# A change to a kernel

A Trainium2 kernel in raw Bass. Each change is traced through the code before it is run; then its result is given, and at the end why.

## The inputs

From the reference program:

~~~python
D_MODEL = 1024
BATCH = 1
SEQ = 512
DEPTH = 1
CHUNK = 64
N_MEM = 256
EPS = 1e-6
ROPE_THETA = 10000.0
NEG = -1e30
A_HEADS = 4
A_DK = 64
A_DV = 2 * A_DK
A_QK_W = A_HEADS * 2 * A_DK
A_WIDTH = A_HEADS * A_DV
Q_BLOCK = 128
B_HEADS = 8
B_DH = 64
B_WIDTH = B_HEADS * B_DH
B_LEFT_CHUNKS = 8
B_MAX_REL = 256
X_HEADS = 4
X_DH = D_MODEL // X_HEADS
D_FF = -(-(8 * D_MODEL) // (3 * 256)) * 256
OFF_QA = 0
OFF_KA = OFF_QA + A_QK_W
OFF_VA = OFF_KA + A_QK_W
OFF_QB = OFF_VA + A_WIDTH
OFF_KB = OFF_QB + B_WIDTH
OFF_VB = OFF_KB + B_WIDTH
OFF_GA = OFF_VB + B_WIDTH
OFF_GB = OFF_GA + D_MODEL
IN_COLS = OFF_GB + D_MODEL
GRID_W = 64
CTX_LEN = 256
D_HYENA = 512
D_GLA = D_MODEL - D_HYENA
GLA_HEADS = 4
GLA_DK = D_GLA // 2
GLA_DV = D_GLA
GLA_HEAD_DK = GLA_DK // GLA_HEADS
GLA_HEAD_DV = GLA_DV // GLA_HEADS
GATE_RANK = 16
GATE_NORMALIZER = 16.0
GLA_CHUNK = 64
SHORT_CONV = 3
FILTER_EMB = 33
FILTER_BANDS = (FILTER_EMB - 1) // 2
FILTER_HIDDEN = 64
FAST_DECAY_PCT = 0.3
def setup_inputs(seed=0):
    out = dict(first_inputs(seed))
    for name, value in second_inputs(seed + 1).items():
        if name != "x":
            out[name + "_2"] = value
    return out
def setup_inputs(seed=0):
    import zlib
    import numpy as np
    out = dict(_drawn_inputs(seed))
    spreads = {}
    factors = {'lam_k1': 3.595,
     'lam_q2': 3.807,
     'rel_bias': 8.0,
     'norm_cross_g': 8.0,
     'norm_mem_g': 6.595,
     'ctx_2': 3.68,
     'c_ctx_2': 4.791,
     'conv_b_2': 3.777,
     'gk_b_fwd_2': 8.0,
     'gk_w_bwd_2': 3.787,
     'gk_b_bwd_2': 8.0,
     'gla_norm_2': 8.0,
     'norm_ffn_g': 5.65,
     'norm_mlp_2': 3.799}
    for name, (base, spread) in spreads.items():
        noise = np.random.default_rng([zlib.crc32(name.encode()), seed]).standard_normal(out[name].shape)
        drawn = base * np.exp(spread * noise) if base else spread * noise
        out[name] = __import__('jax').numpy.asarray(drawn.astype(out[name].dtype))
    for name, factor in factors.items():
        out[name] = (out[name] * factor).astype(out[name].dtype)
    return out
~~~

## The kernel

This version passes the check below. Parts that the changes do not touch are left out, as marked.

~~~python
from contextlib import ExitStack
import concourse.bass as bass
import numpy as np
from concourse import mybir
ALU = mybir.AluOpType
ACT = mybir.ActivationFunctionType
AX = mybir.AxisListType
F32 = mybir.dt.float32
F32R = mybir.dt.float32r
P = 128
D = 1024
DT = D // P
S = 512
ST = S // P
MEM = 256
EPS = 1e-6
# ... lines 17 to 19 left out
A_HEADS, A_DK = 4, 64
B_HEADS, B_DH = 8, 64
# ... lines 22 to 26 left out
MAX_REL = 256
REL = 2 * MAX_REL + 1
# ... lines 29 to 40 left out
SLOTS = 3
SLAB_KT = 8
VEC_ROWS = [("norm_mix_g", 8), ("norm_cross_g", 8), ("norm_mem_g", 8), ("norm_ffn_g", 8),
# ... lines 44 to 51 left out
VECS = _at
VEC_SPLIT = VEC_AT["b_ada_2"]
class Stage:
    def __init__(self, name, n, kt, source, unroll=3):
        self.name, self.n, self.kt, self.source, self.unroll, self.base = name, n, kt, source, unroll, 0
class Pos:
    def __init__(self, stage, it, j, lo):
        self.it, self.j, self.lo = it, j, lo
        self.pair = it * (stage.unroll // 2) + (lo + j) // 2
        self.i = it * stage.unroll + (lo + j)
        b = stage.base + lo + j
        self.slot = b % SLOTS
        self.turn = it * (stage.unroll // SLOTS) + b // SLOTS
        self.u = self.i + stage.base
def each_unit(eng, stage, body, lo=0, hi=None):
    hi = stage.n if hi is None else hi
    k = stage.unroll
    start = lo
    if stage.base + lo < SLOTS:
        for j in range(k):
            body(Pos(stage, 0, j, lo))
        start = lo + k
    n = (hi - start) // k
    if n >= 2:
        with eng.Fori(0, n, 1) as it:
            for j in range(k):
                body(Pos(stage, it, j, start))
        start += n * k
    for j in range(hi - start):
        body(Pos(stage, j // k, j % k, start))
class Own:
    def __init__(self, eng, sem):
        self.eng, self.sem, self.n, self.at = eng, sem, 0, 0
    def mark(self, ins):
        ins.then_inc(self.sem, 1)
        self.n += 1
    def settle(self):
        self.eng.wait_ge(self.sem, self.at + self.n)
    def step(self, ins):
        self.mark(ins)
        self.settle()
    def group(self, first, index, per):
        self.at, self.n = index * per + first, 0
    def leave(self, total):
        self.at, self.n = 0, total
def build(nc, t, out):
    ctx = ExitStack()
    with ctx:
        top = [16512]
        def place(name, shape, dt=F32, at=None):
            size = int(np.prod(shape[1:])) * 4
            if at is None:
                at = top[0]
# ... lines 105 to 107 left out
        def sem(name):
            return ctx.enter_context(nc.semaphore(name))
# ... lines 110 to 114 left out
        hH = place("hH", [P, DT, S], F32R)
        hL = place("hL", [P, DT, S], F32R)
# ... lines 117 to 119 left out
        tmp = [place(f"tmp{i}", [P, S]) for i in range(4)]
        ident = place("ident", [P, P])
        ones = place("ones", [P, P])
        swap = place("swap", [P, P])
        anti = place("anti", [P, P])
        vec = place("vec", [P, VECS])
        cS = place("cS", [P, DT, 2])
        cR = place("cR", [P, DT, 4], F32R)
        mod = place("mod", [P, 48, 2])
# ... lines 129 to 136 left out
        def z(name, kb, shape, dt=F32):
            return place(name, shape, dt, at=Z + int(kb * 1024))
# ... lines 139 to 146 left out
        gates = z("gates", 48, [P, 2 * DT, S])
        tok = z("tok", 48, [P, ST, D])
        rope = z("rope", 64, [P, 2, S])
        vecload = z("vecload", 68, [P, 2, P])
        bias_t = z("bias_t", 80, [P, B_HEADS, S])
        rows = [z(f"rows{i}", 96 + 2 * i, [4, S]) for i in range(4)]
        mod_rows = z("mod_rows", 96, [48, 4, P])
        hankel = z("hankel", 0, [P, B_HEADS, S])
        rel_ext = z("rel_ext", 16, [B_HEADS, 768])
        attT = [hz(f"attT{i}", 8 * i, [P, ST, S]) for i in range(2)]
        pA = [hz(f"pA{i}", 16 + 4 * i, [P, 2, S]) for i in range(2)]
        pB = [hz(f"pB{i}", 16 + 2 * i, [P, S]) for i in range(4)]
# ... lines 159 to 164 stand in the diff
        kc = z("kc", 48, [P, DT, MEM])
        vc = z("vc", 56, [P, 2, D])
        qc = z("qc", 64, [P, DT, S])
        oH = z("oH", 0, [P, DT, S], F32R)
# ... lines 169 to 174 left out
        ctxT = z("ctxT", 96, [P, DT, MEM])
        rc = z("rc", 88, [P, MEM])
        acc2 = z("acc2", 89, [P, S])
        r2 = z("r2", 91, [P, S])
        hy = z("hy", 0, [P, 12, S])
# ... lines 180 to 187 left out
        cH = z("cH", 65, [P, DT, MEM], F32R)
        cL = z("cL", 73, [P, DT, MEM], F32R)
# ... lines 190 to 234 left out
        ps = ctx.enter_context(nc.psum_tensor("ps", [P, 8, S], F32))
        def bank(i, n=S, m=P):
            return ps[0:m, i, 0:n]
# ... lines 238 to 291 left out
        for s_ in stages:
            s_.base = total
            total += s_.n
        st = {s_.name: s_ for s_ in stages}
# ... lines 296 to 300 left out
        unit_done = sem("unit_done")
        bank_free = sem("bank_free")
        res = {n: sem("res_" + n) for n in
               ("rope", "up", "out", "co", "gu", "dn2", "wo", "m1", "m2_3")}
        tok_in, const_in, vec_in, lam_in, rope_in, rel_in = (
            sem(n) for n in ("tok_in", "const_in", "vec_in", "lam_in", "rope_in", "rel_in"))
        vec_t, vec_ok, x_t, x_sq, x_c, x_acc, stat_sum, stat_v, stat_r = (
            sem(n) for n in ("vec_t", "vec_ok", "x_t", "x_sq", "x_c", "x_acc", "stat_sum",
                             "stat_v", "stat_r"))
        silu_c, rel_ok, rel_out, rel_back, rel_mm, bias_ok = (
            sem(n) for n in ("silu_c", "rel_ok", "rel_out", "rel_back", "rel_mm", "bias_ok"))
        rot_done, roped, v_turned, v_kept, sig_done = (
            sem(n) for n in ("rot_done", "roped", "v_turned", "v_kept", "sig_done"))
        cond_ok, mod_in, mod_mm, lam_exp, lam_ok = (
            sem(n) for n in ("cond_ok", "mod_in", "mod_mm", "lam_exp", "lam_ok"))
        row_out = [sem(f"row_out{i}") for i in range(4)]
        scored, maxed, exped, normed, turned, kept, pv_done, pv_out = (
            {k: sem(f"{k}_{n}") for k in "abc"} for n in
            ("scored", "maxed", "exped", "normed", "turned", "kept", "pv_done", "pv_out"))
        head_sq, head_mm, head_v, head_r = (sem(n) for n in ("head_sq", "head_mm", "head_v", "head_r"))
# ... lines 321 to 326 stand in the diff
        kend_mm, kend_kept, state_mm, state_ok, fb_mm, att_ok, o_mm, o_sq = (
            sem(n) for n in ("kend_mm", "kend_kept", "state_mm", "state_ok", "fb_mm", "att_ok", "o_mm", "o_sq"))
        gh_mm, gh_v, gh_r, gh_y = (sem("gla_head_" + n) for n in ("mm", "v", "r", "y"))
        f_mm, f_arg, f_sin, f_out = (sem("filt_" + n) for n in ("mm", "arg", "sin", "out"))
        ab_done, ab_sq, ab_h, ab_l, nrm_mm, nrm_v, nrm_r = (
            sem(n) for n in ("ab_done", "ab_sq", "ab_h", "ab_l", "nrm_mm", "nrm_v", "nrm_r"))
        w_ok, wt_mm, wt_h, wt_l, y_t, y_h, y_l, yt_mm, y2_ok = (
            sem(n) for n in ("w_ok", "wt_mm", "wt_h", "wt_l", "y_t", "y_h", "y_l", "yt_mm", "y2_ok"))
        fin_h, fin_t, fin_c, fin_out = (sem(n) for n in ("fin_h", "fin_t", "fin_c", "fin_out"))
# ... lines 336 to 339 left out
        def vcol(name, i=0):
            c = VEC_AT[name]
            if isinstance(i, int):
                return vec[:, c + i:c + i + 1]
            return vec[:, c:c + 8][:, bass.ds(i, 1)]
        ATT = {"a": (A_HEADS * ST, 2, 3), "b": (B_HEADS * ST, 3, 4), "c": (X_HEADS * ST, 3, 4)}
# ... lines 346 to 357 stand in the diff
                        sp.wait_ge(low_done, pos.u - (SLOTS - 1))
                    dst = wide(raw[pos.slot]) if stage.name == "ada" else raw[pos.slot][:, 0:stage.kt, 0:width(stage)]
                    sp.dma_start(dst, stage.source(pos)).then_inc(slab_in[pos.slot], 16)
                each_unit(sp, stage, load, lo, hi)
            for name in ("rope", "va", "qkb", "vb", "gate"):
                stream(st[name])
            sp.wait_ge(const_in, CONSTS_IN)
            for d, name in enumerate(("gk_w_fwd_2", "gk_w_bwd_2")):
                sp.dma_start(gate_w[d * RANK:(d + 1) * RANK, d, :], t[name][0]).then_inc(gate_in, 16)
# ... lines 367 to 402 left out
        def _(pool):
# ... lines 404 to 412 left out
            def low(stage):
                n = width(stage)
                def one(pos):
                    pool.wait_ge(high_done, pos.u + 1)
                    pool.tensor_tensor(WL[pos.slot][:, 0:stage.kt, 0:n], raw[pos.slot][:, 0:stage.kt, 0:n],
                                       WH[pos.slot][:, 0:stage.kt, 0:n].bitcast(F32),
                                       ALU.subtract).then_inc(low_done, 1)
                each_unit(pool, stage, one)
            for stage in stages:
                low(stage)
# ... lines 423 to 428 stand in the diff
                src = t[name]
# ... lines 430 to 436 stand in the diff
            def high(s_, slot, turn, result=None, value=None):
                act.wait_ge(slab_in[slot], turn * 16 + 16)
                if value is not None:
                    act.wait_ge(result or unit_done, value)
                n = width(s_)
                act.activation(WH[slot][:, 0:s_.kt, 0:n], raw[slot][:, 0:s_.kt, 0:n],
                               ACT.Copy).then_inc(high_done, 1)
            def follow(stage, after=None, result=None, lo=0):
                def inner(pos):
                    high(stage, pos.slot, pos.turn + 1, result, pos.u + 1)
                    if after:
                        after(pos)
                inside = max(lo, stage.n - SLOTS)
                if inside > lo and stage.n > SLOTS:
                    each_unit(act, stage, inner, lo, inside)
                for i in range(max(inside, lo), stage.n):
                    pos = Pos(stage, i // stage.unroll, i % stage.unroll, 0)
                    high_at(stage.base + i + SLOTS, result)
                    if after:
                        after(pos)
# ... lines 457 to 472 stand in the diff
            def finish(stat_name):
                stat(stat_name, r)
                for k in range(DT):
                    act.wait_ge(fin_t, k + 1)
                    act.activation(final[:, :, k * P:(k + 1) * P],
                                   bank(3 + k % 2).rearrange("p (t c) -> p t c", c=P), ACT.Copy).then_inc(fin_c, 1)
            for u in range(SLOTS):
                high(st["rope"], u, 0)
            prep(ST, 0, x)
            act.wait_ge(vec_ok, 1)
            act.activation(cS[:, :, 0], vec[:, VEC_AT["c_2"]:VEC_AT["c_2"] + DT], ACT.Silu).then_inc(silu_c, 1)
            act.activation(cS[:, :, 1], vec[:, VEC_AT["c_ctx_2"]:VEC_AT["c_ctx_2"] + DT], ACT.Silu).then_inc(silu_c, 1)
# ... lines 485 to 490 stand in the diff
                    act.wait_ge(v_turned, n0 + i + 1)
                    act.activation(dst[:, 0:tt, i * P:(i + 1) * P],
                                   bank(5 + (n0 + i) % 2, tt * P).rearrange("p (t c) -> p t c", c=P),
                                   ACT.Copy).then_inc(v_kept, 1)
                return one
            def values(stage, dst, n0, tt=ST):
                one = keep_v(dst, n0, stage, tt)
# ... lines 498 to 508 left out
            def ada_step(i):
                high_at(st["ada"].base + i + SLOTS)
                if i % 4 == 3:
                    b = i // 4
                    if b >= 4:
                        act.wait_ge(row_out[b % 4], 16 * (b // 4))
                    act.activation(rows[b % 4][:], bank(1, S, 4), ACT.Copy).then_inc(bank_free, 4)
                    act.wait_ge(bank_free, st["ada"].base + 4 * b + 4)
                    act.dma_start(mod_dram[:, b * S:(b + 1) * S], rows[b % 4][:]).then_inc(row_out[b % 4], 16)
            def attend(kind):
                items, lag, ahead = ATT[kind]
                comps = 2 if kind == "a" else 1
                for s_ in range(items + lag):
                    if s_ < items:
# ... lines 523 to 525 left out
                        for c in range(comps):
                            j = 2 * (n % 2) + c
                            if kind == "a":
                                src, dst = bank(3 + j, nk), pA[n % 2][:, c, 0:nk]
                                if n >= 2:
                                    act.wait_ge(turned["a"], n - 1)
                                scale = A_DK ** -0.5
                            elif kind == "b":
                                src, dst, scale = pB[n % 4][:, 0:nk], pB[n % 4][:, 0:nk], 1.0
                            else:
                                src, dst, scale = bank(3 + n % 4, nk), pC[n % 4][:, 0:nk], 1.0 / 16
                                if n >= 4:
                                    act.wait_ge(turned["c"], n - 3)
                            k = 2 * (n % 4) + c
# ... lines 540 to 545 stand in the diff
                        kn = keys_of(kind, qt)
                        act.wait_ge(turned[kind], m + 1)
                        if h >= 2:
                            act.wait_ge(pv_done[kind], h - 1)
                        dst = (pcT if kind == "c" else attT)[h % 2]
# ... lines 551 to 558 stand in the diff
                act.wait_ge(row_out[i], 16 * 3)
            act.dma_start(mod_rows[:], mod_dram[:, :].rearrange("c (m p) -> m c p", p=P)).then_inc(mod_in, 16)
# ... lines 561 to 571 stand in the diff
            follow(st["cq"])
            attend("c")
            prep(2, 16, ctxT)
            stat("ctx", rc, MEM)
            follow(st["co"])
            stat("ffn", r)
            def silu(pos):
                if (pos.lo + pos.j) % 2 == 0:
                    act.wait_ge(bank_free, pos.u + 1)
                    act.activation(tmp[pos.slot][:], tmp[pos.slot][:], ACT.Silu).then_inc(silu_done, 1)
# ... lines 582 to 585 left out
            act.activation(r[:], tmp[2][:], ACT.Sqrt).then_inc(stat_r, 1)
            stat("mix2", r2)
            def modulate(n0, n, shift, dh):
                for k in range(DT):
# ... lines 590 to 597 stand in the diff
                act.wait_ge(g_y, g + 1)
                own.step(act.activation(a[:], lg[g % 2][:], ACT.Abs))
                own.step(act.activation(a[:], a[:], ACT.Exp, scale=-1.0))
                act.activation(a[:], a[:], ACT.Ln, bias=ones[:, 0:1]).then_inc(g_ln, 1)
# ... lines 602 to 674 left out
            for i in range(8):
                high_at(st["uu"].base + i + SLOTS)
                if i >= 4:
# ... lines 678 to 680 left out
                    act.activation(YH[:, HT + k, :], tmp[2 * (k % 2) + 1][:], ACT.Copy).then_inc(y_h, 1)
            follow(st["inv"])
            follow(st["wo"])
            stat("mlp2", r)
            modulate(16, S, lambda k: mod[:, 24 + k, 0:1], hH)
            for name in ("m1_0", "m1_1", "m2_0", "m1_2", "m2_1", "m1_3", "m2_2", "m2_3"):
                follow(st[name])
# ... lines 688 to 707 stand in the diff
            def unit(pos, stage, rh, rl, n=S, m=P, extra=None):
                pe.wait_ge(low_done, pos.u + 1)
                if not isinstance(pos.u, int) or pos.u >= SLOTS:
                    pe.wait_ge(bank_free, pos.u - (SLOTS - 1))
                for dst, rh_, rl_, n_ in [(bank(pos.slot, n, m), rh, rl, n)] + ([extra(pos)] if extra else []):
                    k = 0
                    for w, a in ((WH, rh_), (WH, rl_), (WL, rh_)):
                        for q in range(stage.kt):
                            ins = pe.matmul(dst, w[pos.slot][:, q, 0:m], a[:, q, :], start=(k == 0),
                                            stop=(k == 3 * stage.kt - 1))
                            k += 1
                ins.then_inc(unit_done, 1)
            def opening(name, rh, rl, order, ready, group):
# ... lines 721 to 727 stand in the diff
                    for pos in first:
                        for e, (w, a) in enumerate(((WH, rh), (WH, rl), (WL, rh))):
                            ins = pe.matmul(bank(pos.slot), w[pos.slot][:, q, :], a[:, q, :],
                                            start=(c == 0 and e == 0), stop=(c == stage.kt - 1 and e == 2))
                        if c == stage.kt - 1:
                            ins.then_inc(unit_done, 1)
            def after_opening(name, rh, rl, order, ready, group=1):
                opening(name, rh, rl, order, ready, group)
                units(name, rh, rl, S, group)
            def tiles(n0=0, n=DT):
                return [(n0 + k + 1, k) for k in range(n)]
            def units(name, rh, rl, n=S, lo=0, hi=None):
                stage = st[name]
                each_unit(pe, stage, lambda pos: unit(pos, stage, rh, rl, n), lo, hi)
            def finish(stat_name):
                for k in range(DT):
                    pe.wait_ge(fin_h, k + 1)
                    if k >= 2:
                        pe.wait_ge(fin_c, k - 1)
# ... lines 747 to 756 stand in the diff
                for b in range(ST):
                    d = ST - 1 - b
                    ins = pe.matmul(ps[:, 5 + h % 2, b * P:(b + 1) * P], hankel[:, h, d * P:(d + 1) * P],
                                    anti[:], start=(b == 0), stop=True, skip_group_check=True)
# ... lines 761 to 767 stand in the diff
                    if i >= 3:
                        pe.wait_ge(roped, i - 2)
                    pe.matmul(bank(3 + (i - 1) % 2), swap[:], tmp[(i - 1) % 2][:], start=True, stop=True).then_inc(rot_done, 1)
            def turn_v(n0, i, tt=ST, src=None):
                pe.wait_ge(bank_free, n0[0] + i + 1)
# ... lines 773 to 800 left out
            def attend(kind):
                items, lag, _ahead = ATT[kind]
                for s_ in range(items + lag + 1):
                    if s_ < items:
# ... lines 805 to 807 left out
                        if kind == "a":
                            if n >= 2:
                                pe.wait_ge(exped["a"], n - 1)
                            for c in range(2):
                                rows = slice(64 * c, 64 * c + 64)
                                dst = ps[:, 3 + 2 * (n % 2) + c, 0:nk]
# ... lines 814 to 832 left out
                    if 0 <= m < items:
# ... lines 834 to 836 left out
                        src = {"a": lambda c: pA[m % 2][:, 0, c], "b": lambda c: pB[m % 4][:, c],
# ... lines 838 to 841 left out
                    if m >= 1 and m % ST == 0:
# ... lines 843 to 851 left out
                        else:
# ... lines 853 to 860 left out
                            for b in range(ST):
                                ins = pe.matmul(ps[rows, 0, b * P:S], v[:, b, c], attT[h % 2][:, b, b * P:S],
                                                start=(b == 0), stop=True, skip_group_check=True)
                        ins.then_inc(pv_done[kind], 1)
# ... lines 865 to 871 stand in the diff
            attend("b")
# ... lines 873 to 891 stand in the diff
            values("mv", memH, memL, 8, MEM)
            units("cq", hH, hL)
            pe.wait_ge(bank_free, st["co"].base)
# ... lines 895 to 910 left out
            after_opening("hyp", hH, hL, tiles(), md_ok, 2)
# ... lines 912 to 934 left out
            one = with_context("vp")
# ... lines 936 to 1029 left out
            for c in range(HT):
                for tt in range(HT):
                    for j in range(2):
                        src = (tmp[tt][:] if j == 0 else decay[:, tt, :])[:, c * P:(c + 1) * P]
# ... lines 1034 to 1062 left out
            stat("fin2", res["m2_3"], DT)
            finish("fin2")
        @block.vector
        def _(dve):
# ... lines 1067 to 1088 stand in the diff
                stat(stat_name)
                dve.wait_ge(stat_r, stat_no[stat_name] + 1)
                for k in range(DT):
                    if k >= 2:
                        dve.wait_ge(fin_t, k - 1)
# ... lines 1094 to 1119 stand in the diff
            stage = st["rope"]
            for i in range(stage.n + 1):
                if i < stage.n:
                    u = stage.base + i
                    dve.wait_ge(unit_done, u + 1)
                    dve.tensor_tensor(tmp[i % 2][:], bank(u % SLOTS), r[:], ALU.mult).then_inc(bank_free, 1)
# ... lines 1126 to 1133 left out
            def times_r(stage, dst, rr=r, n=S, buffers=None):
                def one(pos):
# ... lines 1136 to 1165 left out
            def attend(kind):
                items, lag, _ahead = ATT[kind]
                for s_ in range(items + 1 + (lag + ST + 3)):
                    if s_ < items:
# ... lines 1170 to 1176 left out
                        elif kind == "b":
                            if n >= 4:
                                dve.wait_ge(turned["b"], n - 3)
                            own.step(dve.tensor_tensor_reduce(
                                out=pB[n % 4][:, 0:nk], in0=bank(3 + n % 4, nk), in1=bias_t[:, h, S - nk:S],
                                scale=float(B_DH) ** -0.5, scalar=-3.0e38, op0=ALU.add, op1=ALU.max,
# ... lines 1183 to 1226 left out
            ins.then_inc(y_ok, 1)
            for h in range(A_HEADS):
                dve.wait_ge(head_mm, h + 1)
                own.step(dve.tensor_scalar(tmp[h][:], bank(3 + h), 1.0 / P, EPS, ALU.mult, ALU.add))
                dve.reciprocal(tmp[h][:], tmp[h][:]).then_inc(head_v, 1)
            for h in range(A_HEADS):
                dve.wait_ge(head_r, h + 1)
                own.step(dve.scalar_tensor_tensor(qA[:, h, :], qA[:, h, :], vcol("subln_g"), tmp[h][:], ALU.mult, ALU.mult))
# ... lines 1235 to 1261 stand in the diff
                    own.step(dve.memset(acc[:], 0.0))
                n0 = own.n
                def one(pos):
                    own.group(n0, pos.i, per)
                    xm = x[:, bass.ds(pos.i, 1), :][:, 0]
                    dve.wait_ge(unit_done, pos.u + 1)
                    if scale is None:
                        dve.tensor_tensor(xm, bank(pos.slot), xm, ALU.add).then_inc(bank_free, 1)
# ... lines 1270 to 1279 left out
                    if g is None:
                        own.settle()
                        dve.tensor_tensor(acc[:], acc[:], tmp[0][:], ALU.add).then_inc(res[done], 1)
                        dve.wait_ge(res[done], pos.i + 1)
# ... lines 1284 to 1286 left out
                    h_, l_ = (y_[:, bass.ds(pos.i, 1), :][:, 0] for y_ in (hH, hL))
                    split(tmp[1][:], h_, l_).then_inc(res[done], 1)
                    dve.wait_ge(res[done], pos.i + 1)
                each_unit(dve, stage, one)
                own.leave(n0 + per * stage.n)
            dve.wait_ge(mod_mm, 1)
            for c in range(2):
                own.step(dve.tensor_tensor(mod[:, :, c], ps[:, 3, c * 48:(c + 1) * 48],
                                           vec[:, VEC_AT["b_ada_2"]:VEC_AT["b_ada_2"] + 48], ALU.add))
                ins = dve.tensor_tensor(mod[:, :, c], ps[:, 3, (2 + c) * 48:(3 + c) * 48], mod[:, :, c], ALU.add)
                if c == 0:
# ... lines 1298 to 1303 stand in the diff
            each_unit(dve, stage, one, 0, 3)
            stat("cross")
            each_unit(dve, stage, one, 3)
            values("mv", 8, rm, MEM)
            dve.wait_ge(stat_r, 3)
# ... lines 1309 to 1315 stand in the diff
                                                  vec[:, VEC_AT[name]:VEC_AT[name] + DT], ALU.add, ALU.mult))
            own.settle()
            c = VEC_AT["norm_final_g"]
            own.step(dve.tensor_tensor(gain[:, 3, :], gain[:, 0, :], vec[:, c:c + DT], ALU.mult))
            dve.wait_ge(stat_r, stat_no["ctx"] + 1)
            residual(st["co"], g="norm_ffn_g", done="co")
            stat("ffn")
            dve.wait_ge(stat_r, stat_no["ffn"] + 1)
            n0 = own.n
            def swiglu(pos):
# ... lines 1326 to 1328 left out
                else:
# ... lines 1330 to 1334 left out
                    h_, l_ = (y_[:, bass.ds(pos.pair, 1), :][:, 0] for y_ in (fH, fL))
# ... lines 1336 to 1352 left out
            def modulate(n0, src, rr, n, which, shift, dh, dl):
                for k in range(DT + 1):
                    if k < DT:
                        if n0 + k >= 3:
                            dve.wait_ge(md_ok, n0 + k - 2)
                        dve.scalar_tensor_tensor(tmp[k % 3][:, 0:n], src[:, k, :], gain[:, which, k:k + 1], rr[:, 0:n],
                                                 ALU.mult, ALU.mult).then_inc(md_t, 1)
                    if k >= 1:
                        q = k - 1
                        dve.wait_ge(md_h, n0 + k)
                        dve.scalar_tensor_tensor(dl[:, q, :], tmp[q % 3][:, 0:n], shift(q), dh[:, q, :].bitcast(F32),
# ... lines 1364 to 1381 stand in the diff
                dve.wait_ge(g_mm, g + 1)
                bias = vcol("gk_b_fwd_2" if g < 2 else "gk_b_bwd_2", g % 2)
                if g >= 2:
                    dve.wait_ge(g_cum, g - 1)
                dve.tensor_scalar(lg[g % 2][:], ps[:, 6:8, :].rearrange("p a b -> p (a b)")[:, 0:S + MEM],
                                  bias, None, ALU.add).then_inc(g_y, 1)
# ... lines 1388 to 1511 left out
            def conv(tile, dst):
                src = hy[:, tile, :]
# ... lines 1514 to 1526 left out
            base = st["sa"].base
# ... lines 1528 to 1541 left out
            base = st["uu"].base
# ... lines 1543 to 1569 left out
            base = st["inv"].base
# ... lines 1571 to 1584 left out
            def hidden(q, n0):
                def one(pos):
# ... lines 1587 to 1591 left out
                    h_, l_ = (y_[:, bass.ds(pos.i, 1), :][:, 0] for y_ in (mH[q % 2], mL[q % 2]))
# ... lines 1593 to 1665 left out
~~~

## The check

Each version is built for the chip and then run in the instruction-level simulator with its race detector on. The run must end, and the outputs must be finite and agree with the reference within bounds. A version can fail by a data race, a semaphore race, a deadlock, NaN or inf, wrong values, a read of memory that it has not written, or a refusal by the build. The simulator fills memory that was never written with NaN and refuses most reads of bytes that still belong to an earlier tile.

## Change 1, to the kernel above

~~~diff
--- before.py
+++ after.py
@@ -159,6 +159,9 @@
         mgH = z("mgH", 0, [P, DT, S], F32R)
         mgL = z("mgL", 16, [P, DT, S], F32R)
         memtok = z("memtok", 32, [P, 2, D])
+        mem_t = [z(f"mem_t{i}", 89 + i, [P, MEM]) for i in range(2)]
+        mem_sq = [z(f"mem_sq{i}", 91 + i, [P, MEM]) for i in range(2)]
+        mem_acc = z("mem_acc", 93, [P, MEM])
         memH = z("memH", 40, [P, DT, MEM], F32R)
         memL = z("memL", 80, [P, DT, MEM], F32R)
         rm = z("rm", 88, [P, MEM])
@@ -321,6 +324,7 @@
         y_ok, silu_done, mem_in, own_v, own_a, mod_ok = (
             sem(n) for n in ("y_ok", "silu_done", "mem_in", "own_v", "own_a", "mod_ok"))
         ctx_in, gate_in, gla_in, filt_in = (sem(n) for n in ("ctx_in", "gate_in", "gla_in", "filt_in"))
+        h_ok = sem("h_ok")
         md_t, md_h, md_ok = (sem(n) for n in ("md_t", "md_h", "md_ok"))
         g_mm, g_y, g_ln, g_cum, g_ex, g_arg, g_ex2, g_qk, g_done = (
             sem("gla_" + n) for n in ("mm", "y", "ln", "cum", "ex", "arg", "ex2", "qk", "done"))
@@ -346,12 +350,13 @@
         def keys_of(kind, qt):
             return 2 if kind == "c" else qt + 1
         block = ctx.enter_context(nc.Block())
-        CONSTS_IN = 16 * 3 + 5
+        CONSTS_IN = 16 * 2 + 5
         @block.sync
         def _(sp):
+            sp.dma_start(ident[:], t["k_square"][0]).then_inc(tok_in, 16)
             sp.dma_start(tok[:], t["x"][0].rearrange("(t p) d -> p t d", p=P)).then_inc(tok_in, 16)
-            for k, dst in enumerate((ident, swap, anti)):
-                sp.dma_start(dst[:], t["k_square"][k]).then_inc(const_in, 16)
+            for k, dst in enumerate((swap, anti)):
+                sp.dma_start(dst[:], t["k_square"][1 + k]).then_inc(const_in, 16)
             def stream(stage, lo=0, hi=None):
                 def load(pos):
                     if not isinstance(pos.u, int) or pos.u >= SLOTS:
@@ -423,6 +428,7 @@
         @block.scalar
         def _(act):
             own = Own(act, own_a)
+            act.dma_start(rel_ext[:, 0:REL], t["rel_bias"][0]).then_inc(rel_in, 16)
             for name, n in VEC_ROWS:
                 c = VEC_AT[name]
                 side, c = (0, c) if c < VEC_SPLIT else (1, c - VEC_SPLIT)
@@ -430,7 +436,6 @@
                 while len(src.shape) > 1:
                     src = src.rearrange("a b -> (a b)") if len(src.shape) == 2 else src.rearrange("a b c -> (a b c)")
                 act.dma_start(vecload[c:c + n, side, :], src.rearrange("(n p) -> n p", p=P)).then_inc(vec_in, 16)
-            act.dma_start(rel_ext[:, 0:REL], t["rel_bias"][0]).then_inc(rel_in, 16)
             act.dma_start(rope[:], t["k_rope"].rearrange("a p s -> p a s")).then_inc(rope_in, 16)
             for k, name in enumerate(("lam_q1", "lam_k1", "lam_q2", "lam_k2")):
                 act.dma_start(lam_parts[:, k, :], t[name][0].partition_broadcast(P)).then_inc(lam_in, 16)
@@ -457,16 +462,16 @@
             def high_at(u, result=None):
                 if u < len(all_units):
                     high(all_units[u][0], u % SLOTS, u // SLOTS, result, u - SLOTS + 1)
+            def prep_tile(n, n0, k, dst, squares):
+                act.wait_ge(x_t, n0 + k + 1)
+                if k >= 2:
+                    act.wait_ge(x_acc, n0 + k - 1)
+                act.activation(dst, bank(3 + k % 2, n), ACT.Copy).then_inc(x_c, 1)
+                act.wait_ge(x_c, n0 + k + 1)
+                act.activation(squares[k % 2][:, 0:n], dst, ACT.Square).then_inc(x_sq, 1)
             def prep(tiles, n0, keep):
-                n = tiles * P
                 for k in range(DT):
-                    act.wait_ge(x_t, n0 + k + 1)
-                    if k >= 2:
-                        act.wait_ge(x_acc, n0 + k - 1)
-                    dst = keep[:, k, :] if keep is not None else tmp[k % 2][:, 0:n]
-                    act.activation(dst, bank(3 + k % 2, n), ACT.Copy).then_inc(x_c, 1)
-                    act.wait_ge(x_c, n0 + k + 1)
-                    act.activation(tmp[2 + k % 2][:, 0:n], dst, ACT.Square).then_inc(x_sq, 1)
+                    prep_tile(tiles * P, n0, k, keep[:, k, :], tmp[2:4])
             def stat(name, dst, n=S):
                 act.wait_ge(stat_v, stat_no[name] + 1)
                 act.activation(dst[:, 0:n], tmp[3][:, 0:n], ACT.Sqrt).then_inc(stat_r, 1)
@@ -485,6 +490,9 @@
             act.wait_ge(lam_ok, 2)
             act.activation(lam_s[:, 2:4], lam_s[:, 0:2], ACT.Exp).then_inc(lam_exp, 1)
             stat("x", r)
+            for h in range(B_HEADS):
+                act.wait_ge(rel_mm, h + 1)
+                act.activation(bias_t[:, h, :], bank(5 + h % 2), ACT.Copy, scale=float(B_DH) ** 0.5).then_inc(bias_ok, 1)
             follow(st["rope"])
             def keep_v(dst, n0, which, tt=ST):
                 def one(i):
@@ -540,6 +548,8 @@
                             ins = act.activation(dst, src, ACT.Exp, bias=tiny[:, k:k + 1], scale=scale,
                                                  accum_out=tiny[:, 8 + k:9 + k])
                         ins.then_inc(exped[kind], 1)
+                        if kind != "c":
+                            ada_step(s_ + (0 if kind == "a" else A_HEADS * ST))
                     m = s_ - lag
                     if m >= 0:
                         h, qt = m // ST, m % ST
@@ -551,8 +561,6 @@
                         act.activation(dst[:, 0:kn, qt * P:(qt + 1) * P],
                                        bank((7, 2)[m % 2], kn * P).rearrange("p (t c) -> p t c", c=P),
                                        ACT.Copy).then_inc(kept[kind], 1)
-                    if kind != "c" and s_ < items:
-                        ada_step(s_ + (0 if kind == "a" else A_HEADS * ST))
             attend("a")
             attend("b")
             for i in range(4):
@@ -561,11 +569,13 @@
             for h in range(A_HEADS):
                 act.wait_ge(head_v, h + 1)
                 act.activation(tmp[h][:], tmp[h][:], ACT.Sqrt).then_inc(head_r, 1)
-            act.wait_ge(y_ok, 2)
-            prep(2, 8, None)
+            for i in range(2 * DT):
+                high_at(st["up"].base + i + SLOTS)
+                if i % 2 and i > 1:
+                    prep_tile(MEM, 8, i // 2 - 1, mem_t[(i // 2 - 1) % 2][:], mem_sq)
+            prep_tile(MEM, 8, DT - 1, mem_t[(DT - 1) % 2][:], mem_sq)
+            follow(st["out"])
             stat("mem", rm, MEM)
-            follow(st["up"])
-            follow(st["out"])
             stat("cross", r)
             follow(st["mk"])
             values(st["mv"], vc, 8, 2)
@@ -590,8 +600,10 @@
                     act.wait_ge(md_t, n0 + k + 1)
                     act.activation(dh[:, k, :], tmp[k % 3][:, 0:n], ACT.Identity, bias=shift(k)).then_inc(md_h, 1)
             modulate(0, S, lambda k: mod[:, k, 0:1], hH)
+            for i in range(SLOTS):
+                high_at(st["hyp"].base + i + SLOTS)
             modulate(8, MEM, lambda k: mod[:, k, 1:2], cH)
-            follow(st["hyp"])
+            follow(st["hyp"], lo=SLOTS)
             follow(st["grp"])
             def soft(g):
                 a = cum[g]
@@ -688,20 +700,15 @@
             finish("fin2")
         @block.tensor
         def _(pe):
-            pe.wait_ge(const_in, CONSTS_IN)
-            pe.wait_ge(vec_in, 16 * len(VEC_ROWS))
-            pe.transpose(ps[:, 3, 0:VEC_SPLIT], vecload[0:VEC_SPLIT, 0, :], ident[0:VEC_SPLIT, 0:VEC_SPLIT])
-            n = VECS - VEC_SPLIT
-            pe.transpose(ps[:, 4, 0:n], vecload[0:n, 1, :], ident[0:n, 0:n]).then_inc(vec_t, 1)
+            def prep_tile(src, tiles, n0, k):
+                if k >= 2:
+                    pe.wait_ge(x_c, n0 + k - 1)
+                for i in range(tiles):
+                    ins = pe.transpose(ps[:, 3 + k % 2, i * P:(i + 1) * P], src[:, i, k * P:(k + 1) * P], ident[:])
+                ins.then_inc(x_t, 1)
             def prep(src, tiles, n0):
                 for k in range(DT):
-                    if n0 == 0 and k == 0:
-                        pe.wait_ge(vec_ok, 1)
-                    if k >= 2:
-                        pe.wait_ge(x_c, n0 + k - 1)
-                    for i in range(tiles):
-                        ins = pe.transpose(ps[:, 3 + k % 2, i * P:(i + 1) * P], src[:, i, k * P:(k + 1) * P], ident[:])
-                    ins.then_inc(x_t, 1)
+                    prep_tile(src, tiles, n0, k)
             def stat(name, ready, value, n=S):
                 pe.wait_ge(ready, value)
                 pe.matmul(bank(7, n), ones[:], acc[:, 0:n], start=True, stop=True).then_inc(stat_sum, 1)
@@ -721,7 +728,8 @@
                 stage = st[name]
                 first = [Pos(stage, 0, j, 0) for j in range(group)]
                 pe.wait_ge(low_done, stage.base + group)
-                pe.wait_ge(bank_free, stage.base - SLOTS + group)
+                if stage.base:
+                    pe.wait_ge(bank_free, stage.base - SLOTS + group)
                 for c, (value, q) in enumerate(order):
                     if value:
                         pe.wait_ge(ready, value)
@@ -747,10 +755,16 @@
                     for i in range(ST):
                         ins = pe.transpose(ps[:, 3 + k % 2, i * P:(i + 1) * P], tmp[k % 2][:, i * P:(i + 1) * P], ident[:])
                     ins.then_inc(fin_t, 1)
-            pe.wait_ge(tok_in, 16)
+            pe.wait_ge(tok_in, 32)
             prep(tok, ST, 0)
+            pe.wait_ge(const_in, CONSTS_IN)
+            pe.wait_ge(vec_in, 16 * len(VEC_ROWS))
+            pe.transpose(ps[:, 5, 0:VEC_SPLIT], vecload[0:VEC_SPLIT, 0, :], ident[0:VEC_SPLIT, 0:VEC_SPLIT])
+            n = VECS - VEC_SPLIT
+            pe.transpose(ps[:, 6, 0:n], vecload[0:n, 1, :], ident[0:n, 0:n]).then_inc(vec_t, 1)
             stat("x", x_acc, DT)
             pe.wait_ge(rel_back, 16)
+            pe.wait_ge(vec_ok, 1)
             for h in range(B_HEADS):
                 if h >= 2:
                     pe.wait_ge(bias_ok, h - 1)
@@ -761,7 +775,9 @@
                 ins.then_inc(rel_mm, 1)
             stage = st["rope"]
             for i in range(stage.n + 1):
-                if i < stage.n:
+                if i == 0:
+                    opening("rope", hH, hL, tiles(), h_ok, 2)
+                elif 1 < i < stage.n:
                     unit(Pos(stage, 0, i, 0), stage, hH, hL)
                 if i >= 1:
                     pe.wait_ge(bank_free, stage.base + i)
@@ -865,7 +881,7 @@
             pe.wait_ge(bank_free, st["ada"].base)
             pe.wait_ge(roped, 8)
             pe.wait_ge(v_kept, 8)
-            pe.wait_ge(bias_ok, B_HEADS)
+            pe.wait_ge(bias_ok, B_HEADS + 1)
             pe.wait_ge(cond_ok, 1)
             attend("a")
             pe.wait_ge(pv_out["a"], A_HEADS)
@@ -873,19 +889,22 @@
             for h in range(A_HEADS):
                 pe.wait_ge(head_sq, h + 1)
                 pe.matmul(bank(3 + h), ones[:], tmp[h][:], start=True, stop=True).then_inc(head_mm, 1)
+            pe.wait_ge(y_ok, 2)
             pe.wait_ge(mem_in, 16)
-            pe.wait_ge(head_v, A_HEADS)
-            prep(memtok, 2, 8)
-            stat("mem", x_acc, 2 * DT, MEM)
-            pe.wait_ge(y_ok, 2)
             stage = st["up"]
-            each_unit(pe, stage, lambda pos: unit(pos, stage, *(
-                (hH[:, 4:8], hL[:, 4:8]) if (pos.lo + pos.j) % 2 else (hH[:, 0:4], hL[:, 0:4]))))
+            for i in range(2 * DT):
+                c = slice(4 * (i % 2), 4 * (i % 2) + 4)
+                unit(Pos(stage, i // 6, i % 6, 0), stage, hH[:, c], hL[:, c])
+                if i % 2:
+                    prep_tile(memtok, 2, 8, i // 2)
             pe.wait_ge(mod_in, 16)
             for c in range(4):
                 ins = pe.transpose(ps[:, 3, c * 48:(c + 1) * 48], mod_rows[:, c, :], ident[0:48, 0:48])
             ins.then_inc(mod_mm, 1)
-            after_opening("out", mgH, mgL, tiles(), res["up"])
+            opening("out", mgH, mgL, tiles(), res["up"], 1)
+            pe.wait_ge(x_acc, 2 * DT)
+            pe.matmul(bank(6, MEM), ones[:], mem_acc[:], start=True, stop=True).then_inc(stat_sum, 1)
+            units("out", mgH, mgL, S, 1)
             units("mk", memH, memL, MEM, 0, 3)
             stat("cross", res["out"], DT)
             units("mk", memH, memL, MEM, 3)
@@ -1067,22 +1086,18 @@
             own = Own(dve, own_v)
             def taken(u):
                 dve.wait_ge(bank_free, u + 1)
-            def stat(name, n=S):
+            def stat(name, n=S, at=7):
                 dve.wait_ge(stat_sum, stat_no[name] + 1)
-                own.step(dve.tensor_scalar(tmp[3][:, 0:n], bank(7, n), 1.0 / D, EPS, ALU.mult, ALU.add))
+                own.step(dve.tensor_scalar(tmp[3][:, 0:n], bank(at, n), 1.0 / D, EPS, ALU.mult, ALU.add))
                 dve.reciprocal(tmp[3][:, 0:n], tmp[3][:, 0:n]).then_inc(stat_v, 1)
             def split(src, dh, dl):
                 own.step(dve.tensor_scalar(dh, src, 1.0, None, ALU.mult))
                 return dve.tensor_tensor(dl, src, dh.bitcast(F32), ALU.subtract)
-            def prep(tiles, n0, kept_, g, dh, dl):
+            def prep(tiles, n0):
                 n = tiles * P
                 own.step(dve.memset(acc[:], 0.0))
                 for k in range(DT):
                     dve.wait_ge(x_sq, n0 + k + 1)
-                    if g is not None:
-                        src = kept_[:, k, :] if kept_ is not None else tmp[k % 2][:, 0:n]
-                        own.step(dve.tensor_scalar(tmp[k % 2][:, 0:n], src, vcol(g, k), None, ALU.mult))
-                        own.step(split(tmp[k % 2][:, 0:n], dh[:, k, :], dl[:, k, :]))
                     dve.tensor_tensor(acc[:, 0:n], acc[:, 0:n], tmp[2 + k % 2][:, 0:n], ALU.add).then_inc(x_acc, 1)
                     dve.wait_ge(x_acc, n0 + k + 1)
             def finish(stat_name, g):
@@ -1094,26 +1109,27 @@
                     dve.scalar_tensor_tensor(tmp[k % 2][:], x[:, k, :], vcol(g, k), r[:], ALU.mult, ALU.mult).then_inc(fin_h, 1)
             dve.wait_ge(rel_in, 16)
             dve.tensor_copy(rel_ext[:, REL:768], rel_ext[:, REL - 1:REL].to_broadcast([B_HEADS, 768 - REL])).then_inc(rel_ok, 1)
+            prep(ST, 0)
+            stat("x")
             dve.wait_ge(vec_t, 1)
-            own.step(dve.tensor_copy(vec[:, 0:VEC_SPLIT], ps[:, 3, 0:VEC_SPLIT]))
-            own.step(dve.tensor_copy(vec[:, VEC_SPLIT:VECS], ps[:, 4, 0:VECS - VEC_SPLIT]))
+            own.step(dve.tensor_copy(vec[:, 0:VEC_SPLIT], ps[:, 5, 0:VEC_SPLIT]))
+            own.step(dve.tensor_copy(vec[:, VEC_SPLIT:VECS], ps[:, 6, 0:VECS - VEC_SPLIT]))
             dve.tensor_scalar(vcol("subln_g"), vcol("subln_g"), 1.0 - LAM_INIT, None, ALU.mult).then_inc(vec_ok, 1)
             dve.wait_ge(vec_ok, 1)
+            for k in range(DT):
+                if k >= 2:
+                    dve.wait_ge(h_ok, k - 1)
+                own.step(dve.tensor_scalar(tmp[k % 2][:], x[:, k, :], vcol("norm_mix_g", k), None, ALU.mult))
+                split(tmp[k % 2][:], hH[:, k, :], hL[:, k, :]).then_inc(h_ok, 1)
+            dve.wait_ge(h_ok, DT)
             dve.wait_ge(lam_in, 64)
             for c in range(2):
                 own.step(dve.tensor_tensor(lam_parts[:, 2 * c, :], lam_parts[:, 2 * c, :], lam_parts[:, 2 * c + 1, :], ALU.mult))
                 dve.reduce_sum(lam_s[:, c:c + 1], lam_parts[:, 2 * c, :], AX.X).then_inc(lam_ok, 1)
-            prep(ST, 0, x, "norm_mix_g", hH, hL)
             dve.wait_ge(lam_exp, 1)
             own.step(dve.tensor_tensor(lam_s[:, 6:7], lam_s[:, 3:4], lam_s[:, 2:3], ALU.subtract))
             own.step(dve.tensor_scalar(lam_s[:, 7:8], lam_s[:, 6:7], -LAM_INIT, None, ALU.add))
-            stat("x")
-            for h in range(B_HEADS):
-                dve.wait_ge(rel_mm, h + 1)
-                ins = dve.tensor_scalar(bias_t[:, h, :], bank(5 + h % 2), float(B_DH) ** 0.5, None, ALU.mult)
-                if h < B_HEADS - 1:
-                    ins.then_inc(bias_ok, 1)
-            own.step(ins)
+            dve.wait_ge(bias_ok, B_HEADS)
             dve.memset(bias_t[0:CHUNK, :, S - CHUNK:S], NEG * float(B_DH) ** 0.5).then_inc(bias_ok, 1)
             dve.wait_ge(stat_r, 1)
             dve.wait_ge(rope_in, 16)
@@ -1235,27 +1251,27 @@
                 ins = split(qA[:, h, :], hH[:, h, :], hL[:, h, :])
             ins.then_inc(y_ok, 1)
             dve.wait_ge(y_ok, 2)
-            prep(2, 8, None, "norm_mem_g", memH, memL)
-            stat("mem", MEM)
-            dve.wait_ge(stat_r, 2)
-            stage = st["up"]
-            n0 = own.n
-            def merge(pos):
-                dve.wait_ge(unit_done, pos.u + 1)
-                if (pos.lo + pos.j) % 2 == 0:
-                    dve.tensor_tensor(tmp[pos.slot][:], bank(pos.slot), gates[:, 0:DT][:, bass.ds(pos.pair, 1), :][:, 0],
-                                      ALU.mult).then_inc(bank_free, 1)
-                else:
-                    own.group(n0, pos.pair, 2)
-                    dve.tensor_tensor(tmp[3][:], bank(pos.slot), gates[:, DT:2 * DT][:, bass.ds(pos.pair, 1), :][:, 0],
-                                      ALU.mult).then_inc(bank_free, 1)
-                    taken(pos.u)
-                    own.step(dve.tensor_tensor(tmp[3][:], tmp[3][:], tmp[(pos.slot - 1) % SLOTS][:], ALU.add))
-                    h_, l_ = (y_[:, bass.ds(pos.pair, 1), :][:, 0] for y_ in (mgH, mgL))
-                    split(tmp[3][:], h_, l_).then_inc(res["up"], 1)
-                    dve.wait_ge(res["up"], pos.pair + 1)
-            each_unit(dve, stage, merge)
-            own.leave(n0 + 2 * DT)
+            def memory_tile(k):
+                m = mem_t[k % 2][:]
+                dve.wait_ge(x_sq, 8 + k + 1)
+                own.mark(dve.tensor_scalar(m, m, vcol("norm_mem_g", k), None, ALU.mult))
+                own.settle()
+                own.step(split(m, memH[:, k, :], memL[:, k, :]))
+                dve.tensor_tensor(mem_acc[:], mem_acc[:], mem_sq[k % 2][:], ALU.add).then_inc(x_acc, 1)
+                dve.wait_ge(x_acc, 8 + k + 1)
+            own.step(dve.memset(mem_acc[:], 0.0))
+            for k in range(DT):
+                for half in range(2):
+                    u = st["up"].base + 2 * k + half
+                    dve.wait_ge(unit_done, u + 1)
+                    dve.tensor_tensor(tmp[2 * half][:], bank(u % SLOTS), gates[:, half * DT + k, :], ALU.mult).then_inc(bank_free, 1)
+                    taken(u)
+                own.step(dve.tensor_tensor(tmp[3][:], tmp[0][:], tmp[2][:], ALU.add))
+                split(tmp[3][:], mgH[:, k, :], mgL[:, k, :]).then_inc(res["up"], 1)
+                dve.wait_ge(res["up"], k + 1)
+                if k:
+                    memory_tile(k - 1)
+            memory_tile(DT - 1)
             def residual(stage, scale=None, g=None, squares=True, done=None, second=None):
                 per = (4 if g else 4 if second else 1) if squares else 0
                 if squares:
@@ -1298,6 +1314,7 @@
                     own.step(ins)
             ins.then_inc(mod_ok, 1)
             residual(st["out"], g="norm_cross_g", done="out")
+            stat("mem", MEM, 6)
             dve.wait_ge(stat_r, 2)
             stage = st["mk"]
             one = times_r(stage, lambda pos: kc[:, bass.ds(pos.i, 1), :][:, 0], rm, MEM)
@@ -1309,7 +1326,7 @@
             stage = st["cq"]
             each_unit(dve, stage, times_r(stage, lambda pos: qc[:, bass.ds(pos.i, 1), :][:, 0]))
             attend("c")
-            prep(2, 16, ctxT, None, None, None)
+            prep(2, 16)
             stat("ctx", MEM)
             for c, (name, m, col) in enumerate((("norm_mix_2", 8, 0), ("norm_mix_2", 8, 1), ("norm_mlp_2", 32, 0))):
                 own.mark(dve.scalar_tensor_tensor(gain[:, c, :], mod[:, m:m + DT, col], 1.0,
@@ -1364,18 +1381,19 @@
                                                  ALU.add, ALU.subtract).then_inc(md_ok, 1)
                 dve.wait_ge(md_ok, n0 + DT)
             modulate(0, x, acc, S, 3, lambda k: mod[:, k, 0:1], hH, hL)
-            for k in range(DT):
-                own.mark(dve.scalar_tensor_tensor(x[:, k, :], x[:, k, :], vcol("norm_final_g", k), r[:], ALU.mult, ALU.mult))
-            modulate(8, ctxT, rc, MEM, 1, lambda k: mod[:, k, 1:2], cH, cL)
-            def copies(name, dst, scale=1.0, also=None):
+            def copies(name, dst, scale=1.0, also=None, lo=0, hi=None):
                 def one(pos):
                     dve.wait_ge(unit_done, pos.u + 1)
                     ins = dve.tensor_scalar(dst(pos), bank(pos.slot, S, width(st[name])), scale, None, ALU.mult)
                     if also:
                         ins = dve.tensor_scalar(also(pos), bank(3 + pos.slot, MEM, width(st[name])), scale, None, ALU.mult)
                     ins.then_inc(bank_free, 1)
-                each_unit(dve, st[name], one)
-            copies("hyp", lambda pos: hy[:, bass.ds(pos.i, 1), :][:, 0])
+                each_unit(dve, st[name], one, lo, hi)
+            copies("hyp", lambda pos: hy[:, bass.ds(pos.i, 1), :][:, 0], hi=SLOTS)
+            for k in range(DT):
+                own.mark(dve.scalar_tensor_tensor(x[:, k, :], x[:, k, :], vcol("norm_final_g", k), r[:], ALU.mult, ALU.mult))
+            modulate(8, ctxT, rc, MEM, 1, lambda k: mod[:, k, 1:2], cH, cL)
+            copies("hyp", lambda pos: hy[:, bass.ds(pos.i, 1), :][:, 0], lo=SLOTS)
             copies("grp", lambda pos: gr[:, 0:S], 1.0, lambda pos: gr[:, S:S + MEM])
             dve.wait_ge(gla_in, 32)
             def gate_in_(g):
~~~

### Trace

1. Hunks in order.
- Placements: mem_t0/1 at Z+89/90, mem_sq0/1 at 91/92, mem_acc at 93 (1 KiB each).
- New semaphore h_ok. CONSTS_IN drops by 16, and ident moves from const_in to tok_in.
- ACT: rel_ext DMA first; prep_tile(n, n0, k, dst, squares); bias_t written by ACT from banks 5/6; ada_step moved before the kept copy; memory preparation interleaved with "up"; stat("mem") moved after "out"; three "hyp" weight loads pulled ahead.
- PE: prep_tile; vec transposes into banks 5/6; opening for "rope"; bias_ok count 9; memory transposes (banks 3/4) interleaved with "up"; memory sum into bank 6 after opening("out").
- DVE: stat gets a bank; prep only sums squares; h_ok loop; unrolled merge with memory_tile; stat("mem", MEM, 6) after residual; copies("hyp") split at SLOTS.

2. Space. memL is [P,8,256] fp32 = 8 KiB at 80 to 88, and rm takes 88 to 89. The new tiles take 89 to 94, and rows and mod_rows start at 96. bias_t covers 80 to 96. Is it still read? Its printed readers are in attend "b". The new tiles are written only after PE passes `pe.wait_ge(y_ok, 2)`, which follows the attention. gates ends at 80. No overlap is live.

3. Start-up. `tok_in` collects 16 from ident and 16 from tok, and PE waits 32, the full total, so both have landed. PE transposes x into banks 3/4. The vec transposes go to banks 5/6, and `pe.wait_ge(vec_ok, 1)` before the rel loop keeps the hankel products from overwriting them while DVE copies. const_in 16*2+5 matches two DMAs plus the same five others.

4. h_ok loop. k=0 and k=1 use tmp[0] and tmp[1]; k=2 waits h_ok 1; k=7 waits h_ok 6. x[:, k] was written by ACT before x_sq, which DVE awaited in prep. tmp[3], holding the statistic, is not touched by the loop. ACT reads it in stat("x") and DVE then waits stat_r 1. PE's opening takes tiles() on h_ok 1..8, matching q 0..7, and uses banks 0 and 1. For base 0 the bank_free wait is skipped, and no one has used those banks. Then i=1 issues no unit, since both were issued at i=0, and i=2 goes on.

5. Bias. ACT copies banks 5/6 with scale 8 and increments bias_ok to 8. DVE waits 8, memsets the corner and makes it 9. PE waits 9. PE at h>=2 waits bias_ok h-1, so the bank's earlier copy is done. ACT reaches these copies after lam_ok 2 and stat_v, neither of which waits on bias_ok, so no cycle appears.

6. ada_step. Its high_at waits for ada unit i; the PE issue point lies in left-out lines. In the printed part the kept copy of step s_ now follows ada_step(s_). Whether PE places the ada unit before a wait for that kept value is not printed, so this stays open.

7. Memory preparation, first trips. PE: units 0 and 1, then prep_tile(0) into bank 3; units 2 and 3, then prep_tile(1) into bank 4; units 4 and 5, then prep_tile(2), which waits x_c 8+1=9. ACT: i=3 does tile 0 (x_c 9), i=5 does tile 1 (x_c 10). Does PE's wait for x_c 9 before tile 2 close a cycle? ACT at i=3 needs unit 3 done, which PE issued before, so it proceeds. DVE does memory_tile(k-1) at k>=1 after merging pair k; ACT tile 2 at i=7 waits x_acc 9, given by memory_tile(0) at k=1. No cycle.

8. In-place scaling of mem_t. ACT writes mem_t, waits x_c, squares it and increments x_sq; DVE waits x_sq, then scales. The next ACT write of that buffer waits x_acc 8+k-1, which follows the split that was stepped. Closed.

9. Last trips. PE at i=15: unit 15, then prep_tile(7), which waits `n0 + k - 1` = 14. That means tiles 0 to 5 have been copied. It writes bank 4. ACT at i=15: `high_at(st["up"].base + i + SLOTS)` waits unit_done for unit 15, runs the weight copy, then prep_tile(6), whose activation reads bank 3+6%2 = 3 and gives x_c 15.

10. What does PE do next? `pe.wait_ge(mod_in, 16)`, then four transposes into `ps[:, 3, c * 48:(c + 1) * 48]`. This is bank 3, columns 0 to 191, inside tile 6's columns 0 to 255. Is there a wait for x_c 15? mod_in is incremented by a DMA that ACT issued right after attend("b"), long before tile 6's copy, so it says nothing of x_c. The old code had `stat("mem", x_acc, 2 * DT, MEM)` before "up", and that ordered bank 3. The new `pe.wait_ge(x_acc, 2 * DT)` comes only after the mod transposes and the opening. No wait on PE between prep_tile(6) and the mod transposes exceeds x_c 14.

11. Does another chain order it? ACT's tile 6 copy comes after unit 15 plus a full weight activation; PE after unit 15 has only two memory transposes, and mod_in is normally complete. So PE very likely overwrites bank 3 before or while ACT reads it. The Trainium skill's PSUM page says a TensorE write against a ScalarE read of one bank and quadrant raises a collision, and that such accesses need a semaphore by bank. Here even the bytes overlap. Memory tile 6 would take modulation values as well.

12. Remaining places. Bank 6 for the memory sum: head statistics finished before y_ok 2, and the mv transposes come after mk. DVE reads it in stat("mem", MEM, 6) after the residual. tmp[3] is read by ACT before DVE passes stat_r 2. The "hyp" split: units 0 to 2 are copied, ACT loads 3 to 5 after unit_done, and both resume at lo=3 with 9 units, three trips of three. Closed.

13. Weighing. The unordered bank 3 access, PE's mod_rows transposes against ACT's copy of memory tile 6, has no closing line on any schedule, so the race detector should meet it. Wrong memory values would follow from the same fault, ranked behind. The ada_step order is unprinted and counts little. A data race on PSUM is forecast.

Verdict before the run: it fails with a data race (chance of passing: 4 in 100).

### Result

The version failed with a data race.

~~~text
PsumBankConflict: PSUM bank conflict (core 0): Activation READ(ps) and the earlier PE WRITE(ps) both use PSUM bank 3, partitions 0-31, and nothing orders them: the earlier instruction is PE instruction #1739 and engine Activation is only synchronized with PE instructions through #1733.
Prior Instruction I-5865 :  PE Matmult out=[dt.float32@ps_set+1680:[[4096, 128], [1, 48]]] in=[dt.float32@ident_67_set:[[128, 48], [1, 48]], dt.float32@mod_rows_97_set+384:[[512, 48], [1, 128]]] start_tensor_calc=True stop_tensor_calc=True is_transpose=True tile_size=(64, 128) tile_position=(0, 0)  update:S[mod_mm]++1
Current Instruction I-3056 : ACT Activation wait:S[x_acc]>=13 out=[dt.float32@mem_t0_111_set:[[256, 128], [1, 256]]] in=[dt.float32@ps_set+1536:[[4096, 128], [1, 256]], 0, 1, 0] func=ActivationFunctionType.Copy  update:S[x_c]++1
~~~

## Trying a fix

Steps 10 and 11 found this: `x_acc` 13 marks memory tile 6, and the named PE write at `ps_set+1680` is the `c = 3` `mod_rows` transpose in bank 3. PE lacks a wait for `x_c` 15, which the repair adds before those transposes.

~~~diff
--- before.py
+++ after.py
@@ -899,4 +899,5 @@
                     prep_tile(memtok, 2, 8, i // 2)
             pe.wait_ge(mod_in, 16)
+            pe.wait_ge(x_c, 8 + DT - 1)
             for c in range(4):
                 ins = pe.transpose(ps[:, 3, c * 48:(c + 1) * 48], mod_rows[:, c, :], ident[0:48, 0:48])
~~~

`x_c` reaches 15 only when ACT has copied memory tile 6 out of bank 3. ACT needs unit 15 and `x_acc` 13 for that, both supplied without the `mod_rows` transposes, so the wait closes no cycle. Tile 7 sits in bank 4, and its copy precedes `x_acc` 16. The remaining risk is a hidden fault further on, in the bank 6 sum or the split of "hyp"; both appear ordered in the printed lines. Chance of passing: 85 in 100.

The patched version passed the check.

The run confirms that ordering PE's `mod_rows` transposes behind `x_c` 15 clears the check; the patched version was not run on a chip. The patch cures the fault with one wait and keeps the whole change. It gives up the overlap of those transposes with ACT's copy of tile 6. Moving them behind the existing `pe.wait_ge(x_acc, 2 * DT)` would be another place to mend; that was not run. No hunk was tested alone.

## Why change 1 failed

The deciding rule is in the Trainium skill's PSUM page: two engines on one bank and quadrant must be ordered. In the passing kernel the same transposes were protected by `stat("mem", x_acc, 2 * DT, MEM)` ahead of "up"; change 1 moved that wait behind them. A chip could be harmed too, by a collision or by tile 6 overwritten in columns 0 to 191 (not run).

The trace in hindsight. The forecast was right. Steps 9 to 11 decided it. Step 2 is false in "The new tiles are written only after PE passes": `mem_acc` is cleared by DVE after its own `dve.wait_ge(y_ok, 2)`, which does not depend on PE's wait. This is harmless, since DVE itself made the last printed reads of `bias_t` and waited for each with `own.step`. Step 6 rested on left-out PE lines; the patched version keeps the moved `ada_step` and passes, so no deadlock lies there in the simulator. The nine "hyp" units in step 12 assume a stage size that is not printed, inferred from `hy`. With that size, "three trips of three" fits DVE but is false for ACT: `follow` loops only up to `stage.n - SLOTS`, which gives two trips of three, and its last three units run outside the loop. This is harmless.

To carry over. When a preparation that alternates PSUM banks is interleaved into a later loop and its final wait moves back, check every access to those banks, by an engine other than the one that reads the tiles, between the last tile and the moved wait: the in-loop wait leaves the last two tiles' readers uncovered.
